# A change to a kernel

A Trainium2 kernel in Tile for eight cores. Each change is traced through the code before it is run; then its result is given, and at the end why.

## The inputs

From the reference program:

~~~python
D_MODEL = 1024
BATCH = 1
SEQ = 512
DEPTH = 2
D_FF = 4 * D_MODEL
EPS = 1e-6
NEG_BIG = -1e30
M_HEADS = 4
M_DIM = D_MODEL // 16
M_WIDTH = M_HEADS * M_DIM
M_CONV = 4
M_CHUNK = 128
A_HEADS = 4
A_DIM = D_MODEL // 16
A_WIDTH = A_HEADS * 2 * A_DIM
ROT_DIM = A_DIM // 4
ROPE_THETA = 500000.0
Q_BLOCK = 128
H_HEADS = 4
H_DK = D_MODEL // 16
H_DV = D_MODEL // 16
H_WIDTH = H_HEADS * H_DV
H_CHUNK = 64
D_MIX = M_WIDTH + A_WIDTH + H_WIDTH
M_COLS = 4 * M_WIDTH + 2 * M_HEADS
A_COLS = 3 * A_WIDTH
H_COLS = 4 * H_WIDTH
D_IN = M_COLS + A_COLS + H_COLS
kernel_name = 'hymba_style_mlstm_diffattn_hgrn2'
_drawn_inputs = setup_float32
def setup_float32(seed: int = 0) -> dict:
    key = jax.random.key(0)
    ks = jax.random.split(key, 20)
    f32 = jnp.float32
    nrm = lambda k, shp, s: jax.random.normal(k, shp, f32) * s
    f_bias = jnp.broadcast_to(jnp.linspace(3.0, 6.0, M_HEADS, dtype=f32), (DEPTH, M_HEADS))
    mlstm_gate_b = jnp.stack([nrm(ks[4], (DEPTH, M_HEADS), 0.1), f_bias + nrm(ks[5], (DEPTH, M_HEADS), 0.1)], axis=1)
    return {
        'x': jax.random.normal(ks[0], (BATCH, SEQ, D_MODEL), f32),
        'norm1_g': 1.0 + nrm(ks[1], (DEPTH, D_MODEL), 0.02),
        'w_in': nrm(ks[2], (DEPTH, D_MODEL, D_IN), D_MODEL ** -0.5),
        'mlstm_conv_w': nrm(ks[3], (DEPTH, M_CONV, 2 * M_WIDTH), M_CONV ** -0.5),
        'mlstm_gate_b': mlstm_gate_b,
        'mlstm_norm_g': 1.0 + nrm(ks[6], (DEPTH, M_DIM), 0.02),
        'diff_q_norm_g': 1.0 + nrm(ks[7], (DEPTH, A_DIM), 0.02),
        'diff_k_norm_g': 1.0 + nrm(ks[8], (DEPTH, A_DIM), 0.02),
        'diff_lambda': nrm(ks[9], (DEPTH, 4, A_DIM), 0.1),
        'diff_subln_g': 1.0 + nrm(ks[10], (DEPTH, 2 * A_DIM), 0.02),
        'hgrn_lb_param': nrm(ks[11], (DEPTH, H_HEADS * H_DK), 1.0),
        'hgrn_norm_g': 1.0 + nrm(ks[12], (DEPTH, H_DV), 0.02),
        'w_out': nrm(ks[13], (DEPTH, D_MIX, D_MODEL), D_MIX ** -0.5),
        'norm2_g': 1.0 + nrm(ks[14], (DEPTH, D_MODEL), 0.02),
        'w_up': nrm(ks[15], (DEPTH, D_MODEL, D_FF), D_MODEL ** -0.5),
        'w_down': nrm(ks[16], (DEPTH, D_FF, D_MODEL), D_FF ** -0.5),
    }
def setup_float32(seed=0):
    import zlib
    import numpy as np
    out = dict(_drawn_inputs(seed))
    spreads = {}
    factors = {'mlstm_norm_g': 8.0,
     'diff_q_norm_g': 4.968,
     'diff_k_norm_g': 4.705,
     'diff_subln_g': 4.471,
     'hgrn_lb_param': 3.101,
     'hgrn_norm_g': 8.0}
    for name, (base, spread) in spreads.items():
        noise = np.random.default_rng([zlib.crc32(name.encode()), seed]).standard_normal(out[name].shape)
        drawn = base * np.exp(spread * noise) if base else spread * noise
        out[name] = __import__('jax').numpy.asarray(drawn.astype(out[name].dtype))
    for name, factor in factors.items():
        out[name] = (out[name] * factor).astype(out[name].dtype)
    return out
def setup_inputs():
    return {k: jnp.asarray(v).astype(jnp.bfloat16) for k, v in setup_float32(0).items()}
~~~

## The kernel

This version passes the check below. Parts that the changes do not touch are left out, as marked.

~~~python
import math
import ml_dtypes
import numpy as np
import concourse.bass as bass
import concourse.tile as tile
from concourse import mybir
AF = mybir.ActivationFunctionType
ALU = mybir.AluOpType
AX = mybir.AxisListType
BF = mybir.dt.bfloat16
F32 = mybir.dt.float32
G8 = [list(range(8))]
T = 512
EPS = 1e-6
DBG = None
LEVELS = [64, 32, 16, 8, 4, 2, 1]
def input_shard_spec():
    c8 = ("core_a", "core_b", "hbm")
    return {
        "w_out": (None, None, c8),
        "w_up": (None, None, c8),
        "w_down": (None, c8, None),
    }
def _consts():
# ... lines 25 to 51 left out
    for m in LEVELS:
        bt = t // (2 * m)
        piv = bt * 2 * m + m - 1
        lv[m] = np.where(t > piv, (u > piv) & (u <= t), (u > t) & (u <= piv)).astype(np.float32)
        masks.append(((u // (2 * m)) == bt) & (t > piv) & (u <= piv))
    masks.append(u == t)
    small = np.stack([m.astype(np.float32) for m in masks[2:]])
    small = small.reshape(6, 4, 32, 4, 32)[:, range(4), :, range(4), :]
    small = small.transpose(0, 2, 1, 3).reshape(128, 6 * 32)
    bm = np.repeat(np.kron(np.eye(4), np.ones((32, 1))), 32, axis=1)
    suf = (u > t).astype(np.float32)
    inc = (u <= t).astype(np.float32)
    c["B"] = np.concatenate(
        [lv[64], lv[32], lv[16], lv[8], lv[4], lv[2], lv[1], suf, lv[4], lv[2], lv[1], inc]
        + [small, small, bm]
        + [np.where(u > t, 1e30, 0.0).astype(np.float32)],
        axis=1,
    ).astype(bf)
    c["F"] = np.concatenate([np.eye(128), inc], axis=1).astype(np.float32)
    return c
def kernel(tc, ins, outs):
    nc = tc.nc
    C = _consts()
    pid = nc.partition_id()
    h4 = pid % 4
    def dump(name, ap):
        if DBG is not None:
            shp = list(ap.shape)
            d = nc.dram_tensor("dbg_" + name, shp, ap.dtype)
            DBG.append(("dbg_" + name, shp))
            nc.sync.dma_start(out=d[:] if len(shp) == 2 else d[:, :, :], in_=ap)
    with tc.tile_pool(name="sb", bufs=1) as sb, tc.tile_pool(name="wk", bufs=2) as wk, tc.tile_pool(
        name="ps", bufs=8, space=bass.MemoryType.PSUM
    ) as ps, tc.manual_schedule(engines={mybir.EngineType.PE, mybir.EngineType.SP}):
        nc.scalar.preload_act_table_set("natural_log_exp_and_others")
        def pt(name):
            return ps.tile([128, 512], F32, name=name, tag="b")
        def ptb(name):
            return ps.tile([128, 1024], BF, name=name, tag="b")
        V, S, PE, POOL = nc.vector, nc.scalar, nc.tensor, nc.gpsimd
        x_ap = ins["x"]
        xin = sb.tile([128, 4, 1024], BF, name="xin", tag="part")
        xo = sb.tile([128, 4, 128], BF, name="xo")
        cid = sb.tile([128, 128], BF, name="cid")
        spg = sb.tile([8, 128], BF, name="spg")
        spo = sb.tile([4, 128], BF, name="spo")
        nc.sync.dma_start(out=cid[:], in_=nc.inline_tensor(C["ident"], name="c_ident")[:, :])
        nc.sync.dma_start(out=spg[0:8, :], in_=ins["norm1_g"][0].rearrange("(k p) -> k p", p=128))
        for b in range(4):
            nc.sync.dma_start(out=xin[:, b, :], in_=x_ap[0, b * 128 : (b + 1) * 128, :])
        sp = sb.tile([16, 128], BF, name="sp")
        nc.vector.memset(sp[:], 0.0)
        rowp = sb.tile([1, 768], BF, name="rowp")
        nc.gpsimd.memset(rowp[:], 0.0)
        win = [sb.tile([128, 8, 514], BF, name=f"win{l}") for l in range(2)]
        wo = [sb.tile([128, 8, 128], BF, name=f"wo{l}") for l in range(2)]
        wu = [sb.tile([128, 8, 512], BF, name=f"wu{l}") for l in range(2)]
        wd = [sb.tile([128, 4, 1024], BF, name=f"wd{l}") for l in range(2)]
        cA = sb.tile([128, 384], BF, name="cA")
        cB = sb.tile([128, 17 * 128], BF, name="cB")
        cT = cB[:, 0:2048].bitcast(F32)
        trif = sb.tile([128, 128], F32, name="trif")
        cT_d = nc.inline_tensor(C["T"], name="c_T")
        cA_d = nc.inline_tensor(C["A"], name="c_A")
        cB_d = nc.inline_tensor(C["B"], name="c_B")
        cF_d = nc.inline_tensor(C["F"], name="c_F")
        def load_win(l):
            w = ins["w_in"][l].rearrange("(k p) c -> p k c", p=128)
            def piece(dst, base, stride, n):
                nc.sync.dma_start(out=win[l][:, :, dst : dst + n], in_=w[:, :, bass.ds(h4 * stride + base, n)])
            return piece
        def load_win_a(l):
            piece = load_win(l)
            for j in (1, 0, 2):
                piece(128 * j, 1032 + 512 * j, 128, 128)
        def load_win_b(l):
            piece = load_win(l)
            for dst, base in (
                (0, 0), (64, 256), (128, 2568), (192, 2824), (256, 768), (320, 3336), (386, 512), (450, 3080),
            ):
                piece(dst, base, 64, 64)
            piece(384, 1024, 1, 1)
            piece(385, 1028, 1, 1)
        def load_rest(l):
            woap = ins["w_out"][l]
            nc.sync.dma_start(out=wo[l][:, 0:4, :], in_=woap[256:768, :].rearrange("(s p) c -> p s c", p=128))
            nc.sync.dma_start(out=wo[l][0:64, 4:8, :], in_=woap[0:256, :].rearrange("(s p) c -> p s c", p=64))
            nc.sync.dma_start(out=wo[l][64:128, 4:8, :], in_=woap[768:1024, :].rearrange("(s p) c -> p s c", p=64))
            nc.sync.dma_start(out=wu[l][:], in_=ins["w_up"][l].rearrange("(k p) c -> p k c", p=128))
            nc.sync.dma_start(out=wd[l][:], in_=ins["w_down"][l].rearrange("(k p) c -> p k c", p=128))
        with tc.If(pid < 4) as cmp:
            POOL.memset(win[1][:, :, 384:514], 0.0)
            load_win_a(0)
            nc.sync.dma_start(out=cA[:], in_=cA_d[:, :])
# ... lines 146 to 153 left out
        with cmp.Else():
            load_win_b(0)
            nc.sync.dma_start(out=trif[:], in_=cF_d[:, 128:256])
            nc.sync.dma_start(out=cB[:], in_=cB_d[:, :])
            nc.gpsimd.dma_start(
                out=rowp[:, 384:388],
                in_=ins["mlstm_gate_b"].rearrange("(o l) a h -> o (l a) h", o=1)[:, :, bass.ds(h4, 1)],
            )
            for hf in range(2):
                nc.gpsimd.dma_start(
                    out=sp[0:8, hf * 64 : hf * 64 + 64],
                    in_=ins["mlstm_conv_w"].rearrange("l j c -> (l j) c")[:, bass.ds(h4 * 64 + hf * 256, 64)],
                )
                nc.gpsimd.dma_start(
                    out=sp[8:10, hf * 64 : hf * 64 + 64], in_=ins["hgrn_lb_param"][:, bass.ds(h4 * 64, 64)]
                )
            nc.gpsimd.dma_start(out=rowp[:, 0:128], in_=ins["mlstm_norm_g"].rearrange("(o l) d -> o (l d)", o=1))
            nc.gpsimd.dma_start(out=rowp[:, 128:256], in_=ins["hgrn_norm_g"].rearrange("(o l) d -> o (l d)", o=1))
            for l in range(2):
                nc.gpsimd.dma_start(
                    out=rowp[:, 256 + 64 * l : 320 + 64 * l],
                    in_=ins["hgrn_lb_param"][l : l + 1, bass.ds(h4 * 64, 64)],
                )
        nc.sync.dma_start(out=spo[0:2, :], in_=ins["norm2_g"][:, bass.ds(pid * 128, 128)])
        nc.sync.dma_start(out=spo[2:4, :], in_=ins["norm1_g"][:, bass.ds(pid * 128, 128)])
        nc.sync.dma_start(
            out=xo[:], in_=x_ap[0, :, bass.ds(pid * 128, 128)].rearrange("(b p) c -> p b c", p=128)
        )
        load_rest(0)
        ones = sb.tile([128, 128], BF, name="ones")
        V.memset(ones[:], 1.0)
        onesf = sb.tile([128, 128], F32, name="onesf")
        V.memset(onesf[:], 1.0)
        epst = sb.tile([128, 1], F32, name="epst")
        V.memset(epst[:], EPS)
        nrow = sb.tile([1, 512], F32, name="nrow")
        POOL.memset(nrow[:], -1e30)
        scol = sb.tile([128, 1], F32, name="scol")
        V.memset(scol[0:64, :], 1.0)
        V.memset(scol[64:128, :], 0.125)
        zr = sb.tile([128, 4], F32, name="zr")
        V.memset(zr[:], 0.0)
        p = ptb("spgt")
        PE.transpose(p[:, 0:8], spg[:], cid[0:8, 0:8])
        gcol = sb.tile([128, 12], F32, name="gcol")
        V.tensor_copy(gcol[:, 0:8], p[:, 0:8])
        identf = sb.tile([128, 128], F32, name="identf")
        V.tensor_copy(identf[:], cid[:])
        sst = sb.tile([128, 4], F32, name="sst0")
        def first_stats():
            for b in range(4):
                xsq = wk.tile([128, 1024], BF, name="xsq", tag="xsq", bufs=1)
                S.activation(xsq[:], xin[:, b, :], AF.Square, accum_out=sst[:, b : b + 1])
        def x_tiles(nm):
            return [sb.tile([128, 8, 260], BF, name=f"x{nm}h{h}", tag=f"xall{h}", bufs=2) for h in range(2)]
        def xtok(xa, k, b):
            return xa[b // 2][:, k, 128 * (b % 2) : 128 * (b % 2) + 128]
        xall = x_tiles("0")
        xres = sb.tile([128, 512], F32, name="xres0")
        def first_res():
            p = ptb("xot")
            for b in range(4):
                PE.transpose(p[:, b * 128 : (b + 1) * 128], xo[:, b, :], cid[:])
            PE.transpose(p[:, 512:516], spo[:], cid[0:4, 0:4])
            V.tensor_copy(xres[:], p[:, 0:512])
            V.tensor_copy(gcol[:, 8:12], p[:, 512:516])
        def first_x(xlo=None):
            for k in range(8):
                p = ptb(f"xt{k}")
                g = gcol[:, k : k + 1]
                for b in range(4):
                    PE.transpose(p[:, b * 128 : (b + 1) * 128], xin[:, b, k * 128 : (k + 1) * 128], cid[:])
                for h in range(2):
                    ph = p[:, 256 * h : 256 * h + 256]
# ... lines 228 to 234 left out
        pc = sb.tile([128, 16], F32, name="pc")
        rb = sb.tile([128, 768], F32, name="rb")
        nlam = sb.tile([128, 2], F32, name="nlam")
        def small_cols():
            p = ptb("spt")
            PE.transpose(p[:, 0:16], sp[:], cid[0:16, 0:16])
            V.tensor_copy(pc[:], p[:, 0:16])
        def small_rows(n):
            for a in range(0, n, 512):
                m = min(512, n - a)
                p = pt("rbp")
                PE.matmul(p[:, 0:m], ones[0:1, :], rowp[:, a : a + m], start=True, stop=True)
                S.copy(rb[:, a : a + m], p[:, 0:m])
        def params_a():
# ... lines 249 to 251 left out
            lp = sb.tile([128, 4, 64], F32, name="lp")
            rl = rb[:, 0:512].rearrange("p (a two d) -> p a two d", two=2, d=64)
            POOL.tensor_tensor(lp[:], rl[:, :, 0, :], rl[:, :, 1, :], op=ALU.mult)
            ls = sb.tile([128, 4], F32, name="ls")
            V.tensor_reduce(ls[:], lp[:], axis=AX.X, op=ALU.add)
            S.activation(ls[:], ls[:], AF.Exp)
            for l in range(2):
                V.tensor_tensor(nlam[:, l : l + 1], ls[:, 2 * l + 1 : 2 * l + 2], ls[:, 2 * l : 2 * l + 1], op=ALU.subtract)
                li = 0.8 - 0.6 * math.exp(-0.3 * l)
                V.tensor_scalar(nlam[:, l : l + 1], nlam[:, l : l + 1], -li, None, op0=ALU.add)
                POOL.tensor_scalar(
                    rb[:, 512 + 128 * l : 640 + 128 * l], rb[:, 512 + 128 * l : 640 + 128 * l], 1.0 - li, None, op0=ALU.mult
                )
        def lower_bound(p0, p1, shape, nm):
            mx = sb.tile(shape, F32, name=nm + "mx")
            e = [sb.tile(shape, F32, name=f"{nm}e{i}") for i in range(2)]
# ... lines 268 to 274 left out
            lb = sb.tile(shape, F32, name=nm + "lb")
            om = sb.tile(shape, F32, name=nm + "om")
            V.tensor_tensor(lb[:], e[1][:], mx[:], op=ALU.mult)
            V.tensor_tensor(om[:], e[0][:], mx[:], op=ALU.mult)
            return lb, om
        def rstd_act(out, in_, scale, eps=True):
            if eps:
                S.activation(out, in_, AF.Ln, scale=scale, bias=epst[0 : in_.shape[0], :])
            else:
                S.activation(out, in_, AF.Ln, scale=scale)
            S.activation(out, out, AF.Exp, scale=-0.5)
        def rstd_into(r, ss, power, hs=slice(0, 4)):
            S.activation(r[:, hs], ss[:, hs], AF.Ln, scale=1.0 / 1024, bias=epst[:])
            S.activation(r[:, hs], r[:, hs], AF.Exp, scale=power)
        def token_rstd(ss, nm, power):
            r = sb.tile([128, 4], F32, name="tr" + nm, tag="tr")
            rstd_into(r, ss, power)
            return r
        def diag4(cols, nm):
            d = sb.tile([128, 4, 128], F32, name="d4" + nm, tag="d4")
            V.tensor_tensor(
                d[:], identf[:].unsqueeze(1).to_broadcast([128, 4, 128]),
                cols[:].unsqueeze(2).to_broadcast([128, 4, 128]), op=ALU.mult,
            )
            return d[:].rearrange("p b t -> p (b t)")
        def rank_sum(xh, ss, h):
            V.tensor_reduce(
                ss[:, 2 * h : 2 * h + 2], xh[:, :, 256:260].rearrange("p r (a b) -> p b r a", a=2), axis=AX.XY, op=ALU.add
            )
        def project(p, w, c0, xa, h, extra=None):
            hs = slice(256 * h, 256 * h + 256)
            for k in range(8):
                PE.matmul(p[:, hs], w[:, k, c0 : c0 + 128], xa[h][:, k, 0:256], start=k == 0, stop=extra is None and k == 7)
                if extra is not None:
                    PE.matmul(p[:, hs], w[:, k, c0 : c0 + 128], extra[h][:, k, :], start=False, stop=k == 7)
        def project_tok(w, xa, b):
            p = pt("ptok")
            for k in range(8):
                PE.matmul(p[:, 0:322], xtok(xa, k, b), w[:, k, 192:514], start=k == 0, stop=k == 7)
            return p
        def mixer_a(l, xa, sst, mixT, sfx, pre=None):
            w = win[l]
            xlo = None
            if l == 0:
                xlo = [sb.tile([128, 8, 256], BF, name=f"xlo{h}", tag=f"gath{h}") for h in range(2)]
# ... lines 320 to 323 left out
            if l == 0:
# ... lines 325 to 329 left out
                rc = sb.tile([128, 4], F32, name="rc0a", tag="rc")
# ... lines 331 to 337 left out
            e4 = sb.tile([128, 4], F32, name="e4" + sfx, tag="Ae4")
# ... lines 339 to 344 left out
            for j, p_ in ((1, pk), (0, pq)):
                us[j] = wk.tile([128, 512], F32, name="qu", tag="f0", bufs=2)
                S.copy(us[j][:], p_[:])
                sqs[j] = wk.tile([128, 512], BF, name="qsq", tag="qsq", bufs=2)
                S.activation(sqs[j][:], us[j][:], AF.Square)
                pgs[j] = wk.tile([128, 128], F32, name="pg", tag="pg", bufs=2)
                POOL.tensor_scalar(pgs[j][:], perm, g0[j], None, op0=ALU.mult)
            qf = sb.tile([128, 512], F32, name="qf" + sfx, tag="Aqf")
            kf = sb.tile([128, 512], F32, name="kf" + sfx, tag="Akf")
            mk = pt("mk")
            PE.matmul(mk[:], onesf[:], ed, start=True, stop=False)
            rots = {1: pt("rot1")}
            PE.matmul(rots[1][:], pgs[1][:], us[1][:], start=True, stop=True)
            PE.matmul(mk[:], bo, sqs[1][:], start=False, stop=True)
            rk = wk.tile([128, 512], F32, name="qr", tag="f3", bufs=1)
            rstd_act(rk[:], mk[:], 1.0, eps=False)
            rots[0] = pt("rot0")
            PE.matmul(rots[0][:], pgs[0][:], us[0][:], start=True, stop=True)
            mq = pt("mq")
            for b in range(4):
                PE.matmul(mq[:, 2 * b : 2 * b + 2], sqs[0][:, b * 128 : (b + 1) * 128], bo[:, 0:128:64], start=True, stop=True)
            qs = sb.tile([128, 4, 2], F32, name="qs" + sfx, tag="Aqs")
            V.tensor_tensor(
                qs[:], mq[:, 0:8].rearrange("p (b c) -> p b c", c=2), e4[:].unsqueeze(2).to_broadcast([128, 4, 2]), op=ALU.add
            )
            rstd_act(qs[:], qs[:], 1.0, eps=False)
            for j in (1, 0):
                t1 = wk.tile([128, 512], F32, name="t1", tag="f1", bufs=2)
                V.scalar_tensor_tensor(t1[:], us[j][:], g0[j], cosT, op0=ALU.mult, op1=ALU.mult)
                t2 = wk.tile([128, 512], F32, name="t2", tag="f2", bufs=2)
                V.tensor_tensor(t2[:], rots[j][:], sinT, op=ALU.mult)
                V.tensor_tensor((qf, t1)[j][:], t1[:], t2[:], op=ALU.add)
                if j == 1:
                    V.tensor_tensor(kf[:], t1[:], rk[:], op=ALU.mult)
            v = sb.tile([128, 4, 128], BF, name="v" + sfx, tag="Av")
            if l == 1:
                for b in range(2):
                    S.activation(v[:, b, :], ptoks[b][:, 64:192], AF.Copy, scale=rc[:, b : b + 1])
            pv = pt("pv")
            for b in range(2 * l, 4):
                for k in range(8):
                    PE.matmul(
                        pv[:, b * 128 : (b + 1) * 128], xtok(xa, k, b), w[:, k, 256:384],
                        start=k == 0, stop=k == 7,
                    )
            for b in range(2 * l, 4):
                S.activation(v[:, b, :], pv[:, b * 128 : (b + 1) * 128], AF.Copy, scale=rc[:, b : b + 1])
            def scores(i):
                n = (i + 1) * 128
                es, dgs = [], []
                for c in range(2):
                    s = pt("psc")
                    cb = 64 * c
                    PE.matmul(s[:, 0:n], qf[cb : cb + 64, i * 128 : n], kf[cb : cb + 64, 0:n], start=True, stop=False)
                    PE.matmul(s[:, i * 128 : n], cid[:], neg, start=False, stop=True)
                    mx = wk.tile([128, 1], F32, name="mx", tag="mx", bufs=8)
                    V.tensor_reduce(mx[:], s[:, 0:n], axis=AX.X, op=ALU.max, negate=True)
                    e = wk.tile([128, 512], BF, name="e", tag="e", bufs=6)
                    sm = wk.tile([128, 1], F32, name="sm", tag="sm", bufs=8)
                    qsc = qs[:, i, c : c + 1]
                    V.tensor_tensor(mx[:], mx[:], qsc, op=ALU.mult)
                    S.activation(e[:, 0:n], s[:, 0:n], AF.Exp, bias=mx[:], scale=qsc, accum_out=sm[:])
                    V.reciprocal(sm[:], sm[:])
                    dg = wk.tile([128, 128], BF, name="dgr", tag="dgr", bufs=6)
                    if c == 0:
                        V.tensor_scalar(dg[:], cid[:], sm[:], None, op0=ALU.mult)
                    else:
                        V.tensor_scalar(dg[:], cid[:], sm[:], nlam[:, l : l + 1], op0=ALU.mult, op1=ALU.mult)
                    es.append(e)
                    dgs.append(dg)
                return es, dgs
            def values(i, es, dgs):
                n = (i + 1) * 128
                ap_ = pt("pat")
                for j in range(i + 1):
                    js = slice(j * 128, (j + 1) * 128)
                    for c in range(2):
                        PE.matmul(ap_[:, js], es[c][:, js], dgs[c][:], start=c == 0, stop=c == 1)
                at = wk.tile([128, 512], BF, name="at", tag="at")
                if i % 2 == 0:
                    S.copy(at[:, 0:n], ap_[:, 0:n])
                else:
                    V.tensor_copy(at[:, 0:n], ap_[:, 0:n])
                o = pt("po")
                for j in range(i + 1):
                    PE.matmul(o[:, 0:128], at[:, j * 128 : (j + 1) * 128], v[:, j, :], start=j == 0, stop=j == i)
                osq = wk.tile([128, 128], F32, name="osq", tag="f4")
                ss = wk.tile([128, 1], F32, name="ss", tag="ss")
                S.activation(osq[:], o[:, 0:128], AF.Square, accum_out=ss[:])
                rstd_act(ss[:], ss[:], 1.0 / 128)
                tok = wk.tile([128, 128], BF, name="tok", tag="Atok")
                V.scalar_tensor_tensor(
                    tok[:], o[:, 0:128], ss[:], rb[:, 512 + 128 * l : 640 + 128 * l], op0=ALU.mult, op1=ALU.mult
                )
                return tok
            def out_t(i, tok):
                p = ptb("mt")
                PE.transpose(p[:, 0:128], tok[:], cid[:])
                V.tensor_copy(mixT[:, i * 128 : (i + 1) * 128], p[:, 0:128])
            order = [1, 0, 3, 2]
            pend, toks = [], []
            for i in order:
                sc = scores(i)
                if pend:
                    j_, sc_ = pend.pop()
                    toks.append((j_, values(j_, *sc_)))
                pend.append((i, sc))
                if len(toks) > 1:
                    out_t(*toks.pop(0))
            j_, sc_ = pend.pop()
            toks.append((j_, values(j_, *sc_)))
            for t_ in toks:
                out_t(*t_)
        def mixer_b(l, xa, sst, mixT, sfx, pre=None):
            w = win[l]
            if l == 0:
                first_x()
                first_stats()
                pm, pqf = pt("pmqk"), pt("pqf")
                for p_, c0 in ((pm, 0), (pqf, 128)):
                    for h in range(2):
                        project(p_, w, c0, xa, h)
                first_res()
                rc = sb.tile([128, 4], F32, name="rc0b", tag="rc")
                rstd_into(rc, sst, -0.5)
                ptoks = []
            else:
                (pm, pqf), ptoks, rc = pre
                rank_sum(xa[1], sst, 1)
                rstd_into(rc, sst, -0.5, slice(2, 4))
            cmask2 = cB[:, 1536:1920].rearrange("p (a t) -> p a t", a=12)
            bmask = cB[:, 1920:2048].rearrange("p (a t) -> p a t", a=4)
            negm = cB[:, 2048:2176]
            def st(shape, dt, nm, **kw):
                return sb.tile(shape, dt, name=nm + sfx, tag="B" + nm, **kw)
            rd = diag4(rc, "b" + sfx)
            x3 = st([128, 4, 192], F32, "x3")
            vh = st([128, 4, 2, 65], BF, "vh")
            gi = st([128, 4, 2], F32, "gi")
            POOL.memset(vh[:, :, :, 64:65], 1.0)
            for b in range(4):
                p = ptoks[b] if b < len(ptoks) else project_tok(w, xa, b)
                rcb = rc[:, b : b + 1]
                V.tensor_scalar(gi[:, b, :], p[:, 192:194], rcb, None, op0=ALU.mult)
# ... lines 489 to 505 left out
            prs = pt("prs")
            PE.matmul(prs[:], onesf[:], rd, start=True, stop=True)
            rsb = sb.tile([128, 512], F32, name="rsb" + sfx, tag="Brsb")
            S.copy(rsb[:], prs[:])
# ... lines 510 to 512 left out
            pF = pt("pF")
            PE.matmul(pF[:, 0:4], trif[:], lfm[:], start=True, stop=False)
            PE.matmul(pF[:, 0:4], onesf[:], lfc[:], start=False, stop=True)
            Fc = st([128, 4], F32, "Fc")
            V.tensor_copy(Fc[:], pF[:, 0:4])
# ... lines 518 to 524 left out
            ub = st([128, 516], BF, "ub")
            POOL.memset(ub[:, 0:3], 0.0)
            V.tensor_tensor(ub[:, 3:515], pm[:], rsb[:], op=ALU.mult)
            dg = st([128, 4, 128], BF, "dg")
            for j in range(4):
                POOL.tensor_scalar(dg[:, j, :], cid[:], pc[:, 4 * l + j : 4 * l + j + 1], None, op0=ALU.mult)
            pcv = pt("pcv")
            for j in range(4):
# ... lines 533 to 552 left out
            xc = wk.tile([128, 512], F32, name="xc", tag="f1", bufs=2)
            V.tensor_scalar(xc[:], pcv[:], -40.0, None, op0=ALU.max)
            Lc = wk.tile([128, 512], F32, name="Lc", tag="f1", bufs=2)
            S.activation(Lc[:], xc[:], AF.Exp, scale=-1.0)
            S.activation(Lc[:], Lc[:], AF.Ln, bias=1.0)
            S.activation(Lc[:], Lc[:], AF.Exp, scale=-1.0)
            qk = st([64, 512], BF, "qk")
            kb = st([64, 512], BF, "kb")
            V.scalar_tensor_tensor(kb[:], xc[64:128, :], scol[64:128, :], Lc[64:128, :], op0=ALU.mult, op1=ALU.mult)
            V.tensor_tensor(qk[:], xc[0:64, :], Lc[0:64, :], op=ALU.mult)
            xqf = wk.tile([128, 2, 256], F32, name="xqf", tag="f2", bufs=2)
            for h in range(2):
                hs, ts = slice(64 * h, 64 * h + 64), slice(256 * h, 256 * h + 256)
                for a in range(2):
                    as_ = slice(64 * a, 64 * a + 64)
                    V.tensor_tensor(xqf[hs, a, :], pqf[as_, ts], rsb[as_, ts], op=ALU.mult)
            V.tensor_scalar(xqf[:], xqf[:], -40.0, None, op0=ALU.max)
            Lq = wk.tile([128, 2, 256], F32, name="Lq", tag="f2", bufs=2)
            S.activation(Lq[:], xqf[:], AF.Exp, scale=-1.0)
            S.activation(Lq[:], Lq[:], AF.Ln, bias=1.0)
            V.tensor_tensor(Lq[:, 1, :], Lq[:, 1, :], xqf[:, 1, :], op=ALU.add)
            S.activation(Lq[:], Lq[:], AF.Exp, scale=-1.0)
            q2 = st([128, 256], BF, "q2")
            k2 = st([128, 256], BF, "k2")
            V.tensor_tensor(q2[:], Lq[:, 0, :], xqf[:, 0, :], op=ALU.mult)
            if l == 0:
                V.tensor_copy(k2[:], Lq[:, 1, :])
            else:
                V.tensor_scalar(k2[:], Lq[:, 1, :], omc[0][:], None, op0=ALU.mult)
            E = st([128, 2, 8, 128], BF, "E")
            EC = st([128, 256], BF, "EC")
            def decay(j):
                ea, eb = pt("ea"), pt("eb")
                for h in range(2):
                    c = 2 * h + j
                    hs = slice(64 * h, 64 * h + 64)
                    cols_b = 512 if j == 0 else 1024
                    for dst, co in ((ea, 0), (eb, cols_b)):
                        PE.matmul(dst[hs, :], lh[:, c, :], cB[:, co : co + 512], start=True, stop=False)
                        PE.matmul(dst[hs, :], ll[:, c, :], cB[:, co : co + 512], start=False, stop=True)
                S.activation(E[:, j, 0:4, :], ea[:].rearrange("p (a t) -> p a t", a=4), AF.Exp)
                S.activation(E[:, j, 4:8, :], eb[:].rearrange("p (a t) -> p a t", a=4), AF.Exp)
            decay(0)
            pMb, pMd = pt("pMb"), pt("pMd")
            PE.matmul(pMb[:], ones[0:1, :], mrow[:], start=True, stop=True)
            PE.matmul(pMd[:], ones[0:1, :], mrow[:], start=True, stop=False)
            for b in range(4):
                PE.matmul(pMd[:, 128 * b : 128 * b + 128], cid[:], negm, start=False, stop=b == 3)
            decay(1)
            ec = pt("ec")
            SUF, INC = cB[:, 896:1024], cB[:, 1408:1536]
            for h, j, mats in (
                (0, 0, ((0, SUF), (1, ones[:]))),
                (0, 1, ((1, SUF),)),
                (1, 0, ((2, INC),)),
                (1, 1, ((3, INC), (2, ones[:]))),
            ):
                hs = slice(64 * h, 64 * h + 64)
                terms = [(t_, c, m) for c, m in mats for t_ in (lh, ll)]
                for n, (t_, c, m) in enumerate(terms):
                    PE.matmul(ec[hs, j * 128 : j * 128 + 128], t_[:, c, :], m, start=n == 0, stop=n == len(terms) - 1)
            S.activation(EC[:], ec[:, 0:256], AF.Exp)
            Ps = []
            for j in range(4):
                n = (4 - j) * 128
                W = wk.tile([128, 512], F32, name="W", tag="f0", bufs=2)
                S.activation(W[:, 0:128], pMd[:, 128 * j : 128 * j + 128], AF.Exp, scale=-1.0, bias=gc[:, j : j + 1])
                if j < 3:
                    S.activation(W[:, 128:n], pMb[:, 128 * (j + 1) :], AF.Exp, scale=-1.0, bias=gc[:, j : j + 1])
                s = pt("pS")
                PE.matmul(s[:, 0:n], kb[:, 128 * j : 128 * j + 128], qk[:, 128 * j :], start=True, stop=True)
                P = st([128, 512], BF, f"P{j}")
                V.tensor_tensor(P[:, 0:n], s[:, 0:n], W[:, 0:n], op=ALU.mult)
                Ps.append(P)
            mo = pt("mo")
            mv = mo[:, 0:260].rearrange("p (b d) -> p b d", b=4)
# ... lines 629 to 631 left out
            X = st([128, 2, 8, 128], BF, "X")
            qv = q2[:].rearrange("p (j t) -> p j t", j=2)
            kv = k2[:].rearrange("p (j t) -> p j t", j=2)
            for li, m in enumerate(LEVELS):
                eng = POOL if m in (16, 2) else V
                for side, src in ((0, kv), (1, qv)):
                    sl = lambda a: a.rearrange("p j (b s m) -> p j b s m", s=2, m=m)[:, :, :, side, :]
# ... lines 639 to 641 left out
            XC = st([64, 256], BF, "XC")
            XQ = st([64, 256], BF, "XQ")
# ... lines 644 to 648 left out
            sgo = st([128, 4, 64], F32, "sgo")
            POOL.tensor_tensor(
                sgo[:], s3[:, :, 64:128], rb[:, 64 * l : 64 * l + 64].unsqueeze(1).to_broadcast([128, 4, 64]), op=ALU.mult
            )
            sgg = st([128, 4, 64], F32, "sgg")
            POOL.tensor_tensor(sgg[:], s3[:, :, 128:192], x3[:, :, 128:192], op=ALU.mult)
            POOL.tensor_tensor(
                sgg[:], sgg[:], rb[:, 128 + 64 * l : 192 + 64 * l].unsqueeze(1).to_broadcast([128, 4, 64]), op=ALU.mult
            )
            tok = st([128, 4, 128], BF, "tok")
            AT = st([128, 2, 2, 128], BF, "AT")
            def intra(h):
# ... lines 661 to 664 left out
                for j in range(2):
                    PE.matmul(pav[0:64, j, 64:128], X[hs, j, 0, 0:64], X[hs, j, 0, 64:128], start=True, stop=True)
                    for b in (0, 64):
                        PE.matmul(
                            pav[b : b + 32, j, b + 32 : b + 64], X[hs, j, 1, b : b + 32], X[hs, j, 1, b + 32 : b + 64],
                            start=True, stop=True,
                        )
                    for li in range(6):
                        for b in range(0, 128, 32):
# ... lines 674 to 676 left out
                            else:
                                a_, b_ = kv[hs, j, bs], qv[hs, j, bs]
                            PE.matmul(pdv[bs, j, li, :], a_, b_, start=True, stop=True)
                md = wk.tile([128, 2, 6, 32], F32, name="md", tag="f5", bufs=2)
                V.tensor_tensor(
# ... lines 682 to 684 left out
                cd = wk.tile([128, 2, 32], F32, name="cd", tag="f6", bufs=2)
# ... lines 686 to 694 left out
            OB = st([128, 6, 128], BF, "OB")
            def inter(h):
                hs = slice(64 * h, 64 * h + 64)
                pb = pt("pB")
                PE.matmul(pb[:, 0:128], X[hs, 0, 7, :], X[hs, 1, 7, :], start=True, stop=True)
                S.copy(OB[:, h, :], pb[:, 0:128])
            def cross():
                pb2 = pt("pB2")
                for s in range(2):
                    PE.matmul(pb2[:, 256 * s : 256 * s + 256], XC[:, 128 * s : 128 * s + 128], XQ[:], start=True, stop=True)
                S.copy(OB[:, 2:6, :], pb2[:].rearrange("p (a t) -> p a t", a=4))
            off = {1: [(0, 0)], 2: [(2, 0), (4, 1)], 3: [(1, 2), (3, 0), (5, 1)]}
            def output(h):
                ho = pt("ho")
                for i in (2 * h, 2 * h + 1):
                    terms = [(AT[:, h, i % 2, :], i)] + [(OB[:, o_, :], s) for o_, s in off.get(i, [])]
                    for n, (a_, s) in enumerate(terms):
                        PE.matmul(
                            ho[:, 64 * (i % 2) : 64 * (i % 2) + 64], a_, vh[:, s, 1, 0:64], start=n == 0, stop=n == len(terms) - 1
                        )
                bs = slice(2 * h, 2 * h + 2)
# ... lines 716 to 718 left out
                for j in range(2):
# ... lines 720 to 722 left out
                    )
            def out_t(h):
                p = ptb("mt")
                for j in range(2):
                    PE.transpose(p[:, j * 128 : (j + 1) * 128], tok[:, 2 * h + j, :], cid[:])
                V.tensor_copy(mixT[:, 256 * h : 256 * h + 256], p[:, 0:256])
            inter(0)
# ... lines 730 to 733 left out
            for b in range(4):
                PE.matmul(pmc[:, b : b + 1], mrow[:, 128 * b : 128 * b + 128], ones[0:1, 0:1], start=True, stop=True)
            enm = st([128, 4], F32, "enm")
            V.tensor_tensor(enm[:], pmc[:, 0:4], Fc[:], op=ALU.add)
# ... lines 738 to 755 left out
            intra(1)
            out_t(0)
            output(1)
            out_t(1)
        def gather(cc, sem, dst, src):
            return cc.remote_dma_broadcast_einops(dst[:], src, remote_sem=sem, repeat="R p f -> S p R f")
        def send_x(cc, sem, xr, gain, dst, nm, h):
            xb = sb.tile([128, 260], BF, name=f"xb{nm}{h}", tag=f"xb{h}")
            sq = wk.tile([128, 256], BF, name="sq", tag="sq")
            S.activation(sq[:], xr, AF.Square)
            V.tensor_scalar(xb[:, 0:256], xr, gain, None, op0=ALU.mult)
            p = pt("pss")
            for b in range(2):
                PE.matmul(p[:, b : b + 1], sq[:, b * 128 : (b + 1) * 128], ones[:, 0:1], start=True, stop=True)
            V.tensor_copy(xb[:, 256:258], p[:, 0:2])
            V.tensor_tensor(xb[:, 258:260], p[:, 0:2], xb[:, 256:258], op=ALU.subtract)
            return gather(cc, sem, dst, xb[:])
        lbr, omr, omc = [], [], []
        pre = None
        for l in range(2):
            mixT = sb.tile([128, 512], BF, name=f"mixT{l}", tag="mixT")
            with tc.If(pid < 4) as cmp:
                mixer_a(l, xall, sst, mixT, f"A{l}", pre)
                if l == 0:
                    load_win_a(1)
            with cmp.Else():
                mixer_b(l, xall, sst, mixT, f"B{l}", pre)
                if l == 0:
                    load_win_b(1)
                    b_, o_ = lower_bound(rb[:, 256:320], rb[:, 320:384], [128, 64], "lbr")
                    lbr.append(b_)
                    omr.append(o_)
                    omc.append(lower_bound(pc[:, 8:9], pc[:, 9:10], [128, 1], "lbc")[1])
            dump(f"mix{l}", mixT[:])
            if l == 0:
                load_rest(1)
            HS = [slice(0, 256), slice(256, 512)]
            xres2 = sb.tile([128, 512], F32, name=f"xres2{l}", tag="xres2")
            mixall = [sb.tile([128, 8, 256], BF, name=f"mixall{l}{h}", tag=f"gath{h}") for h in range(2)]
            x2 = x_tiles(f"m{l}")
            with tc.collective(replica_groups=G8, shared_outs=[t[:] for t in mixall + x2], sems=4) as cc:
                incs = [gather(cc, cc.sems[h], mixall[h], mixT[:, HS[h]]) for h in range(2)]
                incx = []
                for h in range(2):
                    cc.wait_inc(cc.sems[h], incs[h], acquire=[mixall[h][:]])
                    p = pt("pwo")
                    for k in range(8):
                        PE.matmul(p[:, 0:256], wo[l][:, k, :], mixall[h][:, k, :], start=k == 0, stop=k == 7)
                    V.tensor_tensor(xres2[:, HS[h]], p[:, 0:256], xres[:, HS[h]], op=ALU.add)
                    incx.append(send_x(cc, cc.sems[2 + h], xres2[:, HS[h]], gcol[:, 8 + l : 9 + l], x2[h], f"b{l}", h))
                for h in range(2):
                    cc.wait_inc(cc.sems[2 + h], incx[h], acquire=[x2[h][:]])
            dump(f"x1{l}", xres2[:])
            ss2 = sb.tile([128, 4], F32, name=f"ss2{l}", tag="ss2")
            act = sb.tile([128, 4, 512], BF, name=f"act{l}", tag="act")
            part = sb.tile([128, 2, 8, 256], BF, name=f"part{l}", tag="part")
            def up(h):
                rank_sum(x2[h], ss2, h)
                for m in range(4):
                    p = pt("pup")
                    for k in range(8):
                        PE.matmul(
                            p[:, 0:256], wu[l][:, k, 128 * m : 128 * m + 128], x2[h][:, k, 0:256], start=k == 0, stop=k == 7
                        )
                    r = wk.tile([128, 256], BF, name="r", tag="r")
                    S.activation(r[:], p[:, 0:256], AF.Relu)
                    V.tensor_tensor(act[:, m, HS[h]], r[:], r[:], op=ALU.mult)
            def down(h, between=None):
                for m in range(8):
                    if between is not None and m == 5:
                        between()
                    p = pt("pdn")
                    for k in range(4):
                        PE.matmul(
                            p[:, 0:256], wd[l][:, k, 128 * m : 128 * m + 128], act[:, k, HS[h]], start=k == 0, stop=k == 3
                        )
                    if m % 2 == 0:
                        V.tensor_copy(part[:, h, m, :], p[:, 0:256])
                    else:
                        S.copy(part[:, h, m, :], p[:, 0:256])
            def reduce(h, out):
                p = pt("psum")
                for k in range(8):
                    PE.matmul(p[:, 0:256], cid[:], prt[h][:, k, :], start=k == 0, stop=k == 7)
                y = wk.tile([128, 256], F32, name="y", tag="y")
                V.tensor_tensor(y[:], p[:, 0:256], rs2[:, HS[h]], op=ALU.mult)
                V.tensor_tensor(out, y[:], xres2[:, HS[h]], op=ALU.add)
            prt = [sb.tile([128, 8, 256], BF, name=f"prt{l}{h}", tag=f"gath{h}") for h in range(2)]
            if l == 0:
                xres = sb.tile([128, 512], F32, name=f"xresn{l}", tag="xresn")
                xall = x_tiles(f"n{l}")
                sst = sb.tile([128, 4], F32, name="sst1")
# ... lines 848 to 853 left out
            with tc.collective(replica_groups=G8, shared_outs=[t[:] for t in prt] + [t[:] if l == 0 else t for t in dsts], sems=4) as cc:
                s_ = cc.sems
                def exchange(h):
                    return cc.remote_dma_broadcast_einops(prt[h][:], part[:, h, :, :], remote_sem=s_[h], rearrange="R p S f -> S p R f")
                incf = {}
                def finish(h):
                    if l == 0:
                        reduce(h, xres[:, HS[h]])
                        def send():
                            incf[h] = send_x(cc, s_[2 + h], xres[:, HS[h]], gcol[:, 11:12], xall[h], f"c{l}", h)
                        return send
                    xb = sb.tile([128, 256], BF, name=f"xf{h}", tag=f"xb{h}")
                    reduce(h, xb[:])
                    def send():
                        p = ptb("pfin")
                        for b in range(2):
                            PE.transpose(p[:, b * 128 : (b + 1) * 128], xb[:, b * 128 : (b + 1) * 128], cid[:])
                        fo = sb.tile([128, 2, 128], BF, name=f"fo{h}")
                        V.tensor_copy(fo[:], p[:, 0:256].rearrange("p (b d) -> p b d", b=2))
                        incf[h] = cc.remote_dma_broadcast_einops(
                            fin[h], fo[:], remote_sem=s_[2 + h], repeat="R p b d -> S p b (R d)"
                        )
                    return send
                def first_half():
                    rank_sum(xall[0], sst, 0)
                    rc = sb.tile([128, 4], F32, name="rc1", tag="rc")
                    rstd_into(rc, sst, -0.5, slice(0, 2))
                    pf = [pt("pre0"), pt("pre1")]
                    project(pf[0], win[1], 0, xall, 0)
                    return pf, [], rc
# ... lines 884 to 888 left out
                prs = pt("prs2")
                PE.matmul(prs[:], onesf[:], rd, start=True, stop=True)
                rs2 = sb.tile([128, 512], F32, name=f"rs2{l}", tag="rs2")
                S.copy(rs2[:], prs[:])
# ... lines 893 to 905 left out
                if l == 0:
                    for b in range(2):
                        pre[1].append(project_tok(win[1], xall, b))
                cc.wait_inc(s_[3], incf[1], acquire=[dsts[1][:] if l == 0 else dsts[1]])
            if l == 0:
# ... lines 911 to 914 left out
~~~

## The check

Each version is built for the chip and then run in the instruction-level simulator with its race detector on. The run must end, and the outputs must be finite and agree with the reference within bounds. A version can fail by a data race, a semaphore race, a deadlock, NaN or inf, wrong values, a read of memory that it has not written, or a refusal by the build. The simulator fills memory that was never written with NaN and refuses most reads of bytes that still belong to an earlier tile. Tile gives a tile its slot at its first write; tiles of one tag take their slots in the order in which the code first writes them, while other ready work may be reordered; a deadlock over slots is found when the kernel is built.

## Change 1, to the kernel above

~~~diff
--- before.py
+++ after.py
@@ -81,7 +81,7 @@
             DBG.append(("dbg_" + name, shp))
             nc.sync.dma_start(out=d[:] if len(shp) == 2 else d[:, :, :], in_=ap)
     with tc.tile_pool(name="sb", bufs=1) as sb, tc.tile_pool(name="wk", bufs=2) as wk, tc.tile_pool(
-        name="ps", bufs=8, space=bass.MemoryType.PSUM
+        name="ps", bufs=7, space=bass.MemoryType.PSUM
     ) as ps, tc.manual_schedule(engines={mybir.EngineType.PE, mybir.EngineType.SP}):
         nc.scalar.preload_act_table_set("natural_log_exp_and_others")
         def pt(name):
@@ -89,6 +89,10 @@
         def ptb(name):
             return ps.tile([128, 1024], BF, name=name, tag="b")
         V, S, PE, POOL = nc.vector, nc.scalar, nc.tensor, nc.gpsimd
+        idle = ps.tile([128, 512], F32, name="idle", tag="idle", bufs=1)
+        def warm(n):
+            for _ in range(n):
+                PE.matmul(idle[:], cid[:], filler[:], start=True, stop=True)
         x_ap = ins["x"]
         xin = sb.tile([128, 4, 1024], BF, name="xin", tag="part")
         xo = sb.tile([128, 4, 128], BF, name="xo")
@@ -182,6 +186,8 @@
         load_rest(0)
         ones = sb.tile([128, 128], BF, name="ones")
         V.memset(ones[:], 1.0)
+        filler = sb.tile([128, 512], BF, name="filler")
+        POOL.memset(filler[:], 1.0)
         onesf = sb.tile([128, 128], F32, name="onesf")
         V.memset(onesf[:], 1.0)
         epst = sb.tile([128, 1], F32, name="epst")
@@ -441,20 +447,21 @@
                 p = ptb("mt")
                 PE.transpose(p[:, 0:128], tok[:], cid[:])
                 V.tensor_copy(mixT[:, i * 128 : (i + 1) * 128], p[:, 0:128])
-            order = [1, 0, 3, 2]
-            pend, toks = [], []
-            for i in order:
-                sc = scores(i)
-                if pend:
-                    j_, sc_ = pend.pop()
-                    toks.append((j_, values(j_, *sc_)))
-                pend.append((i, sc))
-                if len(toks) > 1:
-                    out_t(*toks.pop(0))
-            j_, sc_ = pend.pop()
-            toks.append((j_, values(j_, *sc_)))
-            for t_ in toks:
-                out_t(*t_)
+            warm(4)
+            sc1 = scores(1)
+            sc0 = scores(0)
+            warm(2)
+            sc3 = scores(3)
+            t1_ = values(1, *sc1)
+            t0_ = values(0, *sc0)
+            sc2 = scores(2)
+            out_t(1, t1_)
+            out_t(0, t0_)
+            t3_ = values(3, *sc3)
+            warm(2)
+            t2_ = values(2, *sc2)
+            out_t(3, t3_)
+            out_t(2, t2_)
         def mixer_b(l, xa, sst, mixT, sfx, pre=None):
             w = win[l]
             if l == 0:
@@ -592,6 +599,7 @@
                         PE.matmul(dst[hs, :], ll[:, c, :], cB[:, co : co + 512], start=False, stop=True)
                 S.activation(E[:, j, 0:4, :], ea[:].rearrange("p (a t) -> p a t", a=4), AF.Exp)
                 S.activation(E[:, j, 4:8, :], eb[:].rearrange("p (a t) -> p a t", a=4), AF.Exp)
+            warm(4)
             decay(0)
             pMb, pMd = pt("pMb"), pt("pMd")
             PE.matmul(pMb[:], ones[0:1, :], mrow[:], start=True, stop=True)
@@ -803,6 +811,7 @@
                         PE.matmul(p[:, 0:256], wo[l][:, k, :], mixall[h][:, k, :], start=k == 0, stop=k == 7)
                     V.tensor_tensor(xres2[:, HS[h]], p[:, 0:256], xres[:, HS[h]], op=ALU.add)
                     incx.append(send_x(cc, cc.sems[2 + h], xres2[:, HS[h]], gcol[:, 8 + l : 9 + l], x2[h], f"b{l}", h))
+                warm(6)
                 for h in range(2):
                     cc.wait_inc(cc.sems[2 + h], incx[h], acquire=[x2[h][:]])
             dump(f"x1{l}", xres2[:])
~~~

### Trace

**Step 1. The diff, hunk by hunk.**
- Pool `ps` goes from `bufs=8` to `bufs=7`. This applies to tag "b", used by every `pt` and `ptb`.
- A new PSUM tile `idle` [128,512] F32 has tag "idle" and `bufs=1`. `warm(n)` issues n matmuls into it with `cid` and `filler`.
- A new SBUF tile `filler` [128,512] BF is set to 1.0 by POOL.
- The tail of `mixer_a` is unrolled by hand. `scores(3)` now precedes `values(1)`, and the tags touched are e, dgr, mx, sm, f4, ss, Atok, at and b. Three `warm` calls are added.
- `mixer_b` gets `warm(4)` before `decay(0)`.
- The first collective gets `warm(6)` between the sends and the waits.

**Step 2. PSUM space.** `pt` is 512 × 4 = 2048 bytes, `ptb` is 1024 × 2 = 2048 bytes, and `idle` is 2048 bytes. Tag "b" takes 7 banks and "idle" takes 1, so all 8 are used and none is exceeded. `idle` therefore shares its bank with no "b" tile. This matters because, as the Trainium skill's PSUM page states, a starting matmul clears the written-bits of its whole bank in the quadrants written. Every `warm` matmul has `start=True` on its own bank, so no open accumulation loses its bits.

**Step 3. Operands of `warm`.** The stationary operand `cid[:]` is bf16 [128,128], the moving operand `filler[:]` is bf16 [128,512], and the output is 512 fp32 columns, exactly one bank. `cid` is loaded by the early `nc.sync.dma_start(out=cid[:], ...)`. All of `filler` is written by `POOL.memset(filler[:], 1.0)`, at top level and before both branches. The memset targets SBUF, so POOL may do it. `warm` looks up `filler` when called, and every call comes after the assignment.

**Step 4. Is `idle` raced or read unwritten?** Nothing reads it: the only lines naming it are its allocation and the `PE.matmul(idle[:], ...)`. Its successive writes are all on TensorE, where matmuls start and complete in program order. Its first write lies in `mixer_a` on one branch and in `mixer_b` on the other, with later writes after the If. `mixT` has that same shape of use, written in both branches and then used outside. No other engine touches this bank, so no collision can occur there.

**Step 5. Tags e and dgr under the new order.** Each `scores` call takes two e and two dgr.
- After `sc1`, `sc0` and `sc3`, 6 are live in each tag, against `bufs=6`.
- `values(1)` reads es and dgs of sc1 in the `pat` matmuls, leaving 4.
- `values(0)` leaves 2.
- `sc2` takes two, making 4.

Would the seventh e, the first of `sc2`, wait on something later on PE? It needs e0 of `sc1`, whose last reader is in `values(1)`, which precedes the `sc2` matmuls in PE order. The count is exact, and no cycle forms. dgr follows the same count.

**Step 6. Tags mx and sm, `bufs=8`.** mx dies at the Exp of its own c. sm dies at the `dg` line. Six of each are in use at most before `values(1)`, and none needs a later matmul.

**Step 7. Atok, `bufs=2`.** `t1_` and `t0_` fill both slots. `scores(2)` takes none. `out_t(1, t1_)` and `out_t(0, t0_)` transpose them before `values(3)` writes a third. `t3_` and `t2_` then fill both again and are read last. Each index goes with its own tokens, so mixT columns 128:256, 0:128, 384:512 and 256:384 are each written once. The tag "at" is written and consumed inside each `values`, with two slots.

**Step 8. Semantics of the reorder.** The removed loop produced pairs (1, 0, 3, 2) and transposed each. The new sequence makes the same four calls of each function with matching arguments. No explicit wait was in the removed block, and dependencies follow from tile accesses. `t1_` does not clash with the local `t1`.

**Step 9. Seven slots for "b": the scores part.** Six psc tiles may be live when `values(1)` asks for `pat`, making 7. The next tile, `po`, needs a freed slot: a psc's, or `pat`'s own after its copy into `at`. A psc is freed after `tensor_reduce` and Exp, which need `qs`, mx, e and sm slots and no later PE work. PE only pauses there.

**Step 10. Seven slots: the rest of `mixer_a`.** At l=1, `pk`, `pq` and two `ptoks` arrive held. Then come `mk`, `rot1`, `rot0`, `mq` and `pv`, which would be nine if nothing were released. Does any release need a PE instruction after an allocation that is blocked? `pk` and `pq` leave by `S.copy(us[j][:], p_[:])`, before `mk` needs anything more. `ptoks` leave by an activation with `rc`, already available. `rots[j]` leave through `t2`. Only `mk` is waiting on a later matmul, and its closing write (`bo, sqs[1]`) follows only `rot1`. One tile held this way cannot block seven slots. Lines 320 to 344 are partly left out.

**Step 11. Seven slots: `mixer_b`.** `pm` and `pqf` are held until the `ub` and `xqf` multiplies, which need `rsb`, produced from `prs`. With four token tiles that makes 6, plus `prs` 7, and the token tiles drain through `rc` alone. Around `decay` the sequence is ea, eb, `pMb`, `pMd`, ea, eb, `ec`: seven names, with ea and eb drained by Exp into E. `pMb` and `pMd` are the real holders. W has two slots, so W2 needs P0, which needs pS0, and W3 needs P1, which needs pS1. While these two banks are held, pS0 and pS1 still find slots among the other five. Then `mo` stays past `pmc`, with pav, pdv, pB and pB2 passing by. The lines of `intra` and 738 to 755 are left out, but the printed holders number one or two.

**Step 12. Seven slots: the collectives.** In the first, pwo and pss pass one at a time. psum, pss and prs2 come and go, and each is read by V or ACT without later PE work. Parts of this (884 to 905) are left out.

**Step 13. `warm(6)` in the first collective.** It touches `idle`, `cid` and `filler` only. These are not shared outputs and carry no semaphore of `cc`. `wait_inc` still follows each `incx[h]` unchanged. In `mixer_b`, `warm(4)` precedes `decay(0)` and holds no "b" slot.

**Step 14. SBUF.** `filler` adds 1024 bytes per partition. The full total cannot be formed, since several tiles lie in left-out lines. The printed ones come to roughly 197,000 bytes against about 213,000 usable, and the growth is small.

**Step 15. Weighing.** No fault was followed to an end. The riskiest new access is the seventh `e` tile under `scores(2)`, closed by `t1_ = values(1, *sc1)` standing before `sc2 = scores(2)`. Next is the smaller "b" pool, closed by consumers that need no later matmul. The remaining doubt is left-out lines holding more banks. The forecast is that the version passes.

Verdict before the run: it passes the check (chance of passing: 86 in 100).

### Result

The version deadlocked.

~~~text
concourse.bass_interp.DeadlockException: Deadlock detected!
Tile eb_2084 (needed by I-2087, InstMatmult from kernel.py::598) is waiting for a slot of tag 'b' of pool 'ps' (bufs=7); all of that tag's slots are held by ea_2083, pMb_2075, pMd_2076, pre0_1582, pre1_1583, ptok_1623, ptok_1632.
Tile W_2123 (needed by I-2124, InstActivation from kernel.py::627) is waiting for a slot of tag 'f0' of pool 'wk' (bufs=2); all of that tag's slots are held by W_2109, W_2116.
If the tiles on a line above must be live at the same time, raise bufs= for their tag or give some of them another tag.
Core 0, ins I-2088, InstMatmult from kernel.py::599 deadlocked waiting for instruction I-2087, InstMatmult from kernel.py::598 to start in instruction I-2088
Core 0, ins I-2089, InstMatmult from kernel.py::598 deadlocked waiting for instruction I-2088, InstMatmult from kernel.py::599 to start in instruction I-2089
Core 0, ins I-2090, InstMatmult from kernel.py::599 deadlocked waiting for instruction I-2089, InstMatmult from kernel.py::598 to start in instruction I-2090
Core 0, ins I-2091, InstMatmult from kernel.py::598 deadlocked waiting for instruction I-2088, InstMatmult from kernel.py::599 to start in instruction I-2091
Core 0, ins I-2092, InstMatmult from kernel.py::599 deadlocked waiting for instruction I-2088, InstMatmult from kernel.py::599 to start in instruction I-2092
Core 0, ins I-2093, InstActivation from kernel.py::600 deadlocked waiting for instruction I-2090, InstMatmult from kernel.py::599 to complete in instruction I-2093
Core 0, ins I-2094, InstActivation from kernel.py::601 deadlocked waiting for instruction I-2088, InstMatmult from kernel.py::599 to complete in instruction I-2094
Core 0, ins I-2094, InstActivation from kernel.py::601 deadlocked waiting for instruction I-2092, InstMatmult from /
~~~

## Trying a fix

The first line names the pool `ps`: seven slots, held by `ea_2083`, `pMb_2075`, `pMd_2076` and `pre0`, `pre1`, two `ptok`, while `eb_2084` waits. The last four are written before the l=1 If and read in its arms, so they evidently stay held through the arm, whatever has drained. Three slots remain. `decay(1)` needs `ea` and `eb` while `pMb`, `pMd` await their W readers: 4 + 2 + 2 = 8. The `W` line follows: the stuck PE queue cannot issue the `pS` matmuls that release `W_2109` and `W_2116`. `bufs=7` set it off, paying for `idle`. The rest of the message is cut. One repair is to return the eighth slot. Moving `decay(1)` first would leave three slots for later tiles, partly unprinted; taking each warm tile from tag "b" covers every such place.

~~~diff
--- before.py
+++ after.py
@@ -82,5 +82,5 @@
             nc.sync.dma_start(out=d[:] if len(shp) == 2 else d[:, :, :], in_=ap)
     with tc.tile_pool(name="sb", bufs=1) as sb, tc.tile_pool(name="wk", bufs=2) as wk, tc.tile_pool(
-        name="ps", bufs=7, space=bass.MemoryType.PSUM
+        name="ps", bufs=8, space=bass.MemoryType.PSUM
     ) as ps, tc.manual_schedule(engines={mybir.EngineType.PE, mybir.EngineType.SP}):
         nc.scalar.preload_act_table_set("natural_log_exp_and_others")
@@ -90,6 +90,6 @@
             return ps.tile([128, 1024], BF, name=name, tag="b")
         V, S, PE, POOL = nc.vector, nc.scalar, nc.tensor, nc.gpsimd
-        idle = ps.tile([128, 512], F32, name="idle", tag="idle", bufs=1)
         def warm(n):
+            idle = pt("idle")
             for _ in range(n):
                 PE.matmul(idle[:], cid[:], filler[:], start=True, stop=True)
~~~

Tag "b" has eight slots again, so `ea`, `eb`, `pMb` and `pMd` fit beside the four carried tiles, and all eight banks are used. Each `warm` now takes one slot briefly; having no reader, it is released once its own matmuls finish, and the next PE tile needed a free slot there anyway. Four free slots suffice for the new `scores` order, since psc tiles drain without PE. Left over are the uncertain SBUF total with `filler` and the tile never read. Chance of passing: 88 in 100.

The patched version passed the check.

The run confirms that eight slots without a separate `idle` bank pass the check; it was not run on a chip. The patch cures the fault for the check. It keeps all `warm` calls and gives up their private bank, so a `warm` may wait for a "b" slot. The forecast's "psc tiles drain without PE" is too broad: the Exps of `scores(2)` need `e` slots that the matmuls of `values(1)` free, but those stand earlier.

## Why change 1 failed

The message lists the four tiles written before the l=1 `If` among the holders while `decay(1)` waits. A tile's release depends on all its accessors, and an `If` is ordered as one unit. From this it is inferred that such a tile, read in the arms, keeps its slot to the join, even after its last reader in one arm. Before the change, `bufs=8` protected `decay(1)`: at l=1 its printed tiles fitted exactly, with no slot to spare.

On a chip. The build stops while the instructions are being ordered, so no program exists and nothing reaches a chip.

The trace in hindsight. Step 11 failed. It said "the token tiles drain through `rc` alone" and that pS0 and pS1 "still find slots among the other five". The first assumed that a reader inside an arm frees a tile allocated before the `If`. Its opening sentence makes the same error at l=1, where `pm` and `pqf` are `pre0` and `pre1` and stay held past the `ub` and `xqf` multiplies, so its closing count of "one or two" holders is also too low there. The second did not place `pS` in PE order: the printed code puts `decay(1)` between `pMd` and `pS`, so `ea` and `eb` must both fit first.

Step 10 counted the four carried tiles correctly, but the count was not taken into `decay`. Step 10 has the same error as step 11 for `mixer_a` at l=1 ("`pk` and `pq` leave by `S.copy`"). Step 9's six live psc tiles plus `pat` cannot occur at l=1 under seven slots, where only three remain. Step 15's claim that consumers "need no later matmul" is false: W2, a reader of `pMb` and `pMd`, needs `pS0`, as step 11 itself had noted. The patched version leaves four slots beside the carried tiles.

To carry over. When a change takes a slot from a tag, count at each allocation the tiles first written before an `If` and used inside its arms as held to the join. Then follow each other holder's release to see whether it needs a matmul queued later on a manually ordered engine.
